# SSD diagonal block: per-head packing of the split operand in the matmuls, decay exponent moved to the Scalar engine, and a matching evacuation

A Trainium2 kernel in Tile, reviewed for correctness before it was run.

## The reference

~~~python
import math
import jax, jax.numpy as jnp
from jax import lax
import numpy as np
D_MODEL = 2048
BATCH = 1
SEQ = 512
DEPTH = 2
N_MIXERS = 2
NORM_EPS = 1e-6
ATT_HEADS = 16
ATT_HEAD_DIM = 128
ATT_WIDTH = ATT_HEADS * ATT_HEAD_DIM
IDX_HEADS = 16
IDX_HEAD_DIM = 64
TOPK_MAX = 256
Q_BLOCK = 128
A_IN = 4 * ATT_WIDTH + IDX_HEADS * IDX_HEAD_DIM + IDX_HEAD_DIM + IDX_HEADS
REL_BUCKETS = 32
REL_MAX_DIST = 128
SSM_EXPAND = 2
SSM_INNER = SSM_EXPAND * D_MODEL
SSM_HEAD_DIM = 64
SSM_HEADS = SSM_INNER // SSM_HEAD_DIM
SSM_GROUPS = 8
SSM_STATE = 128
SSM_CONV = 4
SSM_CHUNK = 128
SSM_CONV_CH = SSM_INNER + 2 * SSM_GROUPS * SSM_STATE
B_IN = SSM_INNER + SSM_CONV_CH + SSM_HEADS
N_A_LAYERS = (DEPTH + N_MIXERS - 1) // N_MIXERS
N_B_LAYERS = DEPTH // N_MIXERS
kernel_name = "hybrid_dsa_ssd_interleaved"
def rmsnorm(x, w):
    xf = x.astype(jnp.float32)
    y = xf * lax.rsqrt(jnp.mean(xf * xf, axis=-1, keepdims=True) + NORM_EPS)
    return (y * w.astype(jnp.float32)).astype(x.dtype)
def rel_bucket(n):
    n = jnp.maximum(n, 0)
    max_exact = REL_BUCKETS // 2
    nf = jnp.maximum(n, 1).astype(jnp.float32)
    large = max_exact + (jnp.log(nf / max_exact) / math.log(REL_MAX_DIST / max_exact)
                         * (REL_BUCKETS - max_exact)).astype(jnp.int32)
    large = jnp.minimum(large, REL_BUCKETS - 1)
    return jnp.where(n < max_exact, n, large)
def dsa_mixer(h, w_in, w_out, rel_bias):
    b, s, _ = h.shape
    proj = h @ w_in
    sizes = [ATT_WIDTH, ATT_WIDTH, ATT_WIDTH, ATT_WIDTH, IDX_HEADS * IDX_HEAD_DIM, IDX_HEAD_DIM, IDX_HEADS]
    offs = list(np.cumsum(sizes)[:-1])
    q, k, v, g, iq, ik, iw = jnp.split(proj, offs, axis=-1)
    q = q.reshape(b, s, ATT_HEADS, ATT_HEAD_DIM)
    k = k.reshape(b, s, ATT_HEADS, ATT_HEAD_DIM)
    v = v.reshape(b, s, ATT_HEADS, ATT_HEAD_DIM)
    iq = iq.reshape(b, s, IDX_HEADS, IDX_HEAD_DIM)
    iw = iw * (IDX_HEADS ** -0.5 * IDX_HEAD_DIM ** -0.5)
    topk = min(TOPK_MAX, s // 4)
    nblk = s // Q_BLOCK
    pos = jnp.arange(s, dtype=jnp.int32)
    scale = ATT_HEAD_DIM ** -0.5
    def blockify(a):
        return jnp.moveaxis(a.reshape(b, nblk, Q_BLOCK, *a.shape[2:]), 1, 0)
    def attend_block(args):
        qb, iqb, iwb, tb = args
        dots = jnp.einsum('bqhd,bsd->bqsh', iqb, ik)
        score = jnp.einsum('bqsh,bqh->bqs', jax.nn.relu(dots), iwb).astype(jnp.float32)
        causal = pos[None, :] <= tb[:, None]
        score = jnp.where(causal[None], score, -jnp.inf)
        _, idx = lax.top_k(score, topk)
        valid = idx <= tb[None, :, None]
        k_sel = jax.vmap(lambda kb, ib: kb[ib])(k, idx)
        v_sel = jax.vmap(lambda vb, ib: vb[ib])(v, idx)
        bias = rel_bias[rel_bucket(tb[None, :, None] - idx)]
        logits = (jnp.einsum('bqhd,bqkhd->bqhk', qb, k_sel).astype(jnp.float32) * scale
                  + jnp.swapaxes(bias, -1, -2).astype(jnp.float32))
        logits = jnp.where(valid[:, :, None, :], logits, -jnp.inf)
        p = jax.nn.softmax(logits, axis=-1).astype(v.dtype)
        return jnp.einsum('bqhk,bqkhd->bqhd', p, v_sel)
    out = lax.map(attend_block, (blockify(q), blockify(iq), blockify(iw), pos.reshape(nblk, Q_BLOCK)))
    out = jnp.moveaxis(out, 0, 1).reshape(b, s, ATT_WIDTH)
    return (out * jax.nn.silu(g)) @ w_out
def segsum(a):
    t = a.shape[-1]
    cs = jnp.cumsum(a, axis=-1)
    diff = cs[..., :, None] - cs[..., None, :]
    mask = jnp.tril(jnp.ones((t, t), dtype=bool))
    return jnp.where(mask, diff, -jnp.inf)
def ssd_scan(xdt, adt, bm, cm):
    b, s, nh, p = xdt.shape
    ng, n = bm.shape[-2:]
    r = nh // ng
    c, l = s // SSM_CHUNK, SSM_CHUNK
    x_ = xdt.reshape(b, c, l, ng, r, p)
    a_ = adt.reshape(b, c, l, ng, r).transpose(0, 3, 4, 1, 2)
    b_ = bm.reshape(b, c, l, ng, n).astype(jnp.float32)
    c_ = cm.reshape(b, c, l, ng, n).astype(jnp.float32)
    a_cs = jnp.cumsum(a_, axis=-1)
    lmat = jnp.exp(segsum(a_))
    cb = jnp.einsum('bclgn,bcsgn->bgcls', c_, b_)
    y_diag = jnp.einsum('bgcls,bgrcls,bcsgrp->bclgrp', cb, lmat, x_)
    decay_states = jnp.exp(a_cs[..., -1:] - a_cs)
    states = jnp.einsum('bclgn,bgrcl,bclgrp->bcgrpn', b_, decay_states, x_)
    chunk_decay = jnp.exp(a_cs[..., -1])
    def step(carry, inp):
        st, dec = inp
        return carry * dec[..., None, None] + st, carry
    init = jnp.zeros((b, ng, r, p, n), jnp.float32)
    _, prev = lax.scan(step, init, (jnp.moveaxis(states, 1, 0), jnp.moveaxis(chunk_decay, 3, 0)))
    prev = jnp.moveaxis(prev, 0, 1)
    y_off = jnp.einsum('bclgn,bcgrpn,bgrcl->bclgrp', c_, prev, jnp.exp(a_cs))
    return (y_diag + y_off).reshape(b, s, nh, p)
def ssd_mixer(h, w_in, conv_w, conv_b, dt_bias, a_log, d_skip, norm_w, w_out):
    b, s, _ = h.shape
    proj = h @ w_in
    z = proj[..., :SSM_INNER]
    xbc = proj[..., SSM_INNER:SSM_INNER + SSM_CONV_CH]
    dt = proj[..., SSM_INNER + SSM_CONV_CH:]
    xbc = lax.conv_general_dilated(xbc, conv_w[:, None, :].astype(xbc.dtype), window_strides=(1,),
                                   padding=[(SSM_CONV - 1, 0)], dimension_numbers=('NWC', 'WIO', 'NWC'),
                                   feature_group_count=SSM_CONV_CH) + conv_b
    xbc = jax.nn.silu(xbc)
    xs = xbc[..., :SSM_INNER].reshape(b, s, SSM_HEADS, SSM_HEAD_DIM)
    gn = SSM_GROUPS * SSM_STATE
    bm = xbc[..., SSM_INNER:SSM_INNER + gn].reshape(b, s, SSM_GROUPS, SSM_STATE)
    cm = xbc[..., SSM_INNER + gn:].reshape(b, s, SSM_GROUPS, SSM_STATE)
    dt = jax.nn.softplus((dt + dt_bias).astype(jnp.float32))
    a = -jnp.exp(a_log.astype(jnp.float32))
    xf = xs.astype(jnp.float32)
    y = ssd_scan(xf * dt[..., None], dt * a, bm, cm)
    y = y + xf * d_skip.astype(jnp.float32)[:, None]
    y = y.reshape(b, s, SSM_INNER).astype(h.dtype)
    y = rmsnorm(y * jax.nn.silu(z), norm_w)
    return y @ w_out
def setup_inputs(seed: int = 0) -> dict:
    key = jax.random.key(seed)
    ks = jax.random.split(key, 16)
    f32 = jnp.float32
    x = jax.random.normal(ks[0], (BATCH, SEQ, D_MODEL), f32)
    norm_w = 1.0 + 0.02 * jax.random.normal(ks[1], (DEPTH, D_MODEL), f32)
    a_w_in = jax.random.normal(ks[2], (N_A_LAYERS, D_MODEL, A_IN), f32) * D_MODEL ** -0.5
    a_w_out = jax.random.normal(ks[3], (N_A_LAYERS, ATT_WIDTH, D_MODEL), f32) * ATT_WIDTH ** -0.5
    rel_bias = 0.5 * jax.random.normal(ks[4], (REL_BUCKETS, ATT_HEADS), f32)
    b_w_in = jax.random.normal(ks[5], (N_B_LAYERS, D_MODEL, B_IN), f32) * D_MODEL ** -0.5
    b_conv_w = jax.random.normal(ks[6], (N_B_LAYERS, SSM_CONV, SSM_CONV_CH), f32) * SSM_CONV ** -0.5
    b_conv_b = 0.01 * jax.random.normal(ks[7], (N_B_LAYERS, SSM_CONV_CH), f32)
    dt0 = jnp.exp(jax.random.uniform(ks[8], (N_B_LAYERS, SSM_HEADS), f32,
                                     math.log(1e-3), math.log(1e-1)))
    b_dt_bias = dt0 + jnp.log(-jnp.expm1(-dt0))
    b_a_log = jnp.log(jax.random.uniform(ks[9], (N_B_LAYERS, SSM_HEADS), f32, 1.0, 16.0))
    b_d = 1.0 + 0.1 * jax.random.normal(ks[10], (N_B_LAYERS, SSM_HEADS), f32)
    b_norm_w = 1.0 + 0.02 * jax.random.normal(ks[11], (N_B_LAYERS, SSM_INNER), f32)
    b_w_out = jax.random.normal(ks[12], (N_B_LAYERS, SSM_INNER, D_MODEL), f32) * SSM_INNER ** -0.5
    final_norm_w = 1.0 + 0.02 * jax.random.normal(ks[13], (D_MODEL,), f32)
    return {"x": x, "norm_w": norm_w, "a_w_in": a_w_in, "a_w_out": a_w_out, "rel_bias": rel_bias,
            "b_w_in": b_w_in, "b_conv_w": b_conv_w, "b_conv_b": b_conv_b, "b_dt_bias": b_dt_bias,
            "b_a_log": b_a_log, "b_d": b_d, "b_norm_w": b_norm_w, "b_w_out": b_w_out,
            "final_norm_w": final_norm_w}
def reference(x, norm_w, a_w_in, a_w_out, rel_bias, b_w_in, b_conv_w, b_conv_b, b_dt_bias,
              b_a_log, b_d, b_norm_w, b_w_out, final_norm_w):
    for i in range(DEPTH):
        h = rmsnorm(x, norm_w[i])
        j = i // N_MIXERS
        if i % N_MIXERS == 0:
            x = x + dsa_mixer(h, a_w_in[j], a_w_out[j], rel_bias)
        else:
            x = x + ssd_mixer(h, b_w_in[j], b_conv_w[j], b_conv_b[j], b_dt_bias[j], b_a_log[j],
                              b_d[j], b_norm_w[j], b_w_out[j])
    return rmsnorm(x, final_norm_w)
_drawn_inputs = setup_inputs
def setup_inputs(seed=0):
    import zlib
    import numpy as np
    out = dict(_drawn_inputs(seed))
    spreads = {}
    factors = {'b_conv_b': 5.589, 'b_norm_w': 4.043, 'final_norm_w': 2.774}
    for name, (base, spread) in spreads.items():
        noise = np.random.default_rng([zlib.crc32(name.encode()), seed]).standard_normal(out[name].shape)
        drawn = base * np.exp(spread * noise) if base else spread * noise
        out[name] = __import__('jax').numpy.asarray(drawn.astype(out[name].dtype))
    for name, factor in factors.items():
        out[name] = (out[name] * factor).astype(out[name].dtype)
    return out
~~~

## The kernel before

This version passed the check below.

Parts that the change does not touch are left out, as marked.

~~~python
import math
from contextlib import ExitStack
import numpy as np
import concourse.bass as bass
import concourse.tile as tile
from concourse import mybir
from concourse._compat import with_exitstack
F32 = mybir.dt.float32
F32R = mybir.dt.float32r
AF = mybir.ActivationFunctionType
ALU = mybir.AluOpType
AX = mybir.AxisListType.X
P = 128
S = 512
D = 2048
KD = D // P
NB = S // P
HA = 16
HI = 64
TOPK = 128
EPS = 1e-6
INNER = 4096
KI = INNER // P
HB = 64
G = 8
STATE = 128
LEAD = 3
HOP = 2
WARM = 12
NEG = -1e30
FILL = -1e37
GONE = -3e38
C_NW0, C_NW1, C_FW, C_BNW, C_CW, C_CB, C_D = 0, 16, 32, 48, 80, 272, 320
NCOLS = 352
@with_exitstack
def kernel_body(
    ctx: ExitStack,
    tc: tile.TileContext,
    xT: bass.AP,
    wa: bass.AP,
# ... lines 41 to 51 left out
):
    nc = tc.nc
    ve, sc, te, gp, sy = nc.vector, nc.scalar, nc.tensor, nc.gpsimd, nc.sync
    const = ctx.enter_context(tc.tile_pool(name="const", bufs=1))
    raw_pool = ctx.enter_context(tc.tile_pool(name="raw", bufs=3))
    slots = ctx.enter_context(tc.tile_pool(name="slots", bufs=86))
    small = ctx.enter_context(tc.tile_pool(name="small", bufs=24))
    banks = ctx.enter_context(tc.tile_pool(name="banks", bufs=8, space=bass.MemoryType.PSUM))
    dram = ctx.enter_context(tc.tile_pool(name="dram", bufs=1, space=bass.MemoryType.DRAM))
    ctx.enter_context(tc.manual_schedule())
    def T(name, dt=F32):
        return slots.tile([P, S], dt, tag="u", name=name)
    def SM(name, n=4):
        return small.tile([P, 4], F32, tag="sm", name=name)[:, :n]
    def PS(name):
        return banks.tile([P, S], F32, tag="s", name=name)
    def f(ap):
        return ap.bitcast(F32)
    def mul(out, a, b):
        ve.tensor_tensor(out=out, in0=a, in1=b, op=ALU.mult)
    def add(out, a, b):
        ve.tensor_tensor(out=out, in0=a, in1=b, op=ALU.add)
    def sub(out, a, b):
        ve.tensor_tensor(out=out, in0=a, in1=b, op=ALU.subtract)
    def split(hi, lo, src):
        sc.copy(out=hi, in_=src)
        yield HOP
        sub(lo, src, f(hi))
    def split_scaled(name, src, col):
        hi, lo = T(name + "h", F32R), T(name + "l", F32R)
        sc.activation(out=hi, in_=src, func=AF.Copy, scale=col)
        yield HOP
        ve.scalar_tensor_tensor(out=lo, in0=src, scalar=col, in1=f(hi), op0=ALU.mult, op1=ALU.subtract)
        return hi, lo
    ones = const.tile([P, P], F32, name="ones")
    ve.memset(ones, 1.0)
    warm = PS("warm")
    for _ in range(WARM):
        te.matmul(warm[:, :P], ones, ones, start=True, stop=True)
    cols = const.tile([P, NCOLS], F32, name="cols")
    heads = const.tile([HB, 2], F32, name="heads")
    sy.dma_start(out=cols, in_=cols_in)
    ve.tensor_scalar(out=cols[:, C_CW:C_D], in0=cols[:, C_CW:C_D], scalar1=0.5, scalar2=None, op0=ALU.mult)
    def col(base, k):
        return cols[:, base + k : base + k + 1]
    ident = const.tile([P, P], F32, name="ident")
    tri = const.tile([P, P], F32, name="tri")
    cmax = const.tile([P, P], F32, name="cmax")
    m0 = const.tile([P, P], F32, name="m0")
    ve.memset(cmax, 3e38)
    ve.memset(m0, 0.0)
    gp.affine_select(out=ident, in_=ones, pattern=[[1, P]], compare_op=ALU.is_equal, fill=0.0,
                     base=0, channel_multiplier=-1)
    gp.affine_select(out=tri, in_=ones, pattern=[[1, P]], compare_op=ALU.is_ge, fill=0.0,
                     base=0, channel_multiplier=-1)
    gp.affine_select(out=cmax, in_=cmax, pattern=[[-1, P]], compare_op=ALU.is_ge, fill=FILL,
                     base=0, channel_multiplier=1)
    gp.affine_select(out=m0, in_=m0, pattern=[[-1, P]], compare_op=ALU.is_ge, fill=NEG,
                     base=0, channel_multiplier=1)
    rbc = const.tile([P, S], F32, name="rbc")
    rcol = const.tile([P, 4], F32, name="rcol")
    qscale = const.tile([P, 4], F32, name="qscale")
    iwc = const.tile([P, NB, HA], F32, name="iwc")
    dt_tok = const.tile([P, NB, HB], F32, name="dt_tok")
    naloc = const.tile([P, NB, HB], F32, name="naloc")
    dtd = const.tile([P, 2, HB], F32, name="dtd")
    negA = const.tile([HB, 1], F32, name="negA")
    threads = []
    now = [0]
    def spawn(gen, delay=1):
        threads.append([now[0] + delay, gen])
    def run(gen):
        if gen is not None:
            spawn(gen, 0)
            step_threads()
    def step_threads():
        for th in list(threads):
            while th[0] <= now[0]:
                try:
                    th[0] = now[0] + max(next(th[1]) or 1, 1)
                except StopIteration:
                    threads.remove(th)
                    break
    class Dense:
        def __init__(self, src, ncol, nk, operand, evac, t0=0, t1=S, packed=False, early=None,
                     order=None, keep=(), given=None):
            self.order = list(order or range(nk // 4))
            self.keep, self.given = keep, given
            self.src, self.ncol, self.nk, self.operand, self.evac = src, ncol, nk, operand, evac
            self.t0, self.t1, self.packed, self.early = t0, t1, packed, early
            self.raw = {}
            self.w = {}
        def load(self, c, eng=sy):
            r = raw_pool.tile([P, 16 * P], F32, tag="raw", name="raw")
            src = self.src if self.nk == 16 else self.src[c]
            eng.dma_start(out=r[:, : 16 * self.ncol], in_=src.rearrange("p k j -> p (k j)"))
            n = 4 * self.ncol
            for u in range(4):
                self.raw[4 * c + u] = r[:, u * n : (u + 1) * n]
        def load_unit(self, u, eng):
            r = T("rawu")
            eng.dma_start(out=r, in_=self.src[:, 4 * u : 4 * u + 4].rearrange("p k j -> p (k j)"))
            self.raw[u] = r
        def split_hi(self, u):
# ... lines 156 to 158 left out
            if self.packed:
                w = T("wp", F32R).rearrange("p (k j) -> p k j", k=4)
                self.w[u] = [w[:, :, : self.ncol], w[:, :, self.ncol : 2 * self.ncol], w[:, :, : 2 * self.ncol]]
            else:
                self.w[u] = [T(nm, F32R)[:, :n].rearrange("p (k j) -> p k j", k=4) for nm in ("wh", "wl")]
            sc.copy(out=self.w[u][0], in_=self.raw[u].rearrange("p (k j) -> p k j", k=4))
        def split_lo(self, u):
            if self.given and u in self.given.keep:
                return
            hi, lo = self.w[u][:2]
            sub(lo, self.raw.pop(u).rearrange("p (k j) -> p k j", k=4), f(hi))
        def mm(self, u, kk):
            first = u == self.order[0] and kk == 0
            if first:
                self.acc = PS("acc")
            ts, m = slice(self.t0, self.t1), self.ncol
            out = self.acc[:, : self.t1 - self.t0]
            held = self.given.w if self.given and u in self.given.keep else self.w
            w = [a[:, kk] for a in held[u]]
            k = 4 * u + kk
            xh, xl = self.operand(k)
            last = u == self.order[-1] and kk == 3
            if self.packed:
                te.matmul(out[: 2 * m], w[2], xh[:, ts], start=first, stop=last, skip_group_check=True)
                te.matmul(out[:m], w[0], xl[:, ts], start=False, stop=last, skip_group_check=True)
            else:
                te.matmul(out[:m], w[0], xh[:, ts], start=first, stop=False)
                te.matmul(out[:m], w[0], xl[:, ts], start=False, stop=False)
                te.matmul(out[:m], w[1], xh[:, ts], start=False, stop=last)
            if kk == 3 and u not in self.keep:
                del held[u]
            if last:
                run(self.evac(out if self.packed else out[:m]))
    class TokenMajor:
        given, early = None, None
# ... lines 194 to 196 left out
        def load(self, c, eng=sy):
            r = raw_pool.tile([P, 16 * P], F32, tag="raw", name="raw")
# ... lines 199 to 201 left out
        def split_hi(self, u):
            self.w[u] = [T("wh", F32R), T("wl", F32R)]
            sc.copy(out=self.w[u][0], in_=self.raw[u])
        def split_lo(self, u):
            sub(self.w[u][1], self.raw.pop(u), f(self.w[u][0]))
        def mm(self, u, b):
            if u == 0 and b == 0:
                self.acc = [PS("acc") for _ in range(NB)]
            wh, wl = self.w[u]
            xh, xl = self.operand(u)
            bs, out = slice(b * P, (b + 1) * P), self.acc[b]
            te.matmul(out, xh[:, bs], wh, start=u == 0, stop=False)
            te.matmul(out, xh[:, bs], wl, start=False, stop=False)
            te.matmul(out, xl[:, bs], wh, start=False, stop=u == 15)
            if b == NB - 1:
                del self.w[u]
            if u == 15:
# ... lines 219 to 231 left out
    def rms_chain(acc, count, want_cols, done):
        ss = PS("ss")
        for b in range(NB):
            te.matmul(ss[:, b : b + 1], acc[:, b * P : (b + 1) * P], ones[:, 0:1], start=True, stop=True)
        r = yield from rsqrt_cols(ss[:, :4], count)
        yield 4
        bc = PS("bc")
        for b in range(NB):
            te.matmul(bc[:, b * P : (b + 1) * P], r[:, b : b + 1].to_broadcast([P, P]), ident,
                      start=True, stop=True)
# ... lines 242 to 244 left out
        if done:
            done()
    def rsqrt_cols(ss, count):
        n = ss.shape[1]
        v, r, t = SM("v", n), SM("r", n), SM("t", n)
        ve.tensor_scalar(out=v, in0=ss, scalar1=1.0 / count, scalar2=EPS, op0=ALU.mult, op1=ALU.add)
        sc.activation(out=t, in_=v, func=AF.Sqrt)
        yield HOP
        ve.reciprocal(out=r, in_=t)
        mul(t, v, r)
        mul(t, t, r)
        ve.tensor_scalar(out=t, in0=t, scalar1=-0.5, scalar2=1.5, op0=ALU.mult, op1=ALU.add)
        mul(r, r, t)
        return r
    class SquareSum:
        def __init__(self):
            self.acc = None
        def push(self, x):
            q = T("sq")
            sc.activation(out=q, in_=x, func=AF.Square)
            yield HOP
            if self.acc is None:
                self.acc = q
            else:
                add(self.acc, self.acc, q)
    xf, xhl = {}, {}
    def load_x(k, eng):
        xf[k] = T("x")
        eng.dma_start(out=xf[k], in_=xT[k])
    def prep_x(k):
        xhl[k] = yield from split_scaled("x", xf[k], col(C_NW0, k))
    opA = lambda k: xhl[k]
    sum0 = SquareSum()
# ... lines 278 to 285 left out
    bias_scr = dram.tile([HA, P * 385], F32, name="bias_scr")
# ... lines 287 to 364 left out
    def topk_thread(i, w):
        s = score.pop(i)
        for r in range(TOPK // 8):
            m8 = small.tile([P, 8], F32, tag="m8", name="m8")
# ... lines 369 to 382 left out
    def evac_g(h):
        def go(ps):
            s = T("silug")
            yield from silu_from(ps, s)
            if h in o_wait:
                o = o_wait.pop(h)
                mul(o, o, s)
                og[h] = o
# ... lines 391 to 418 left out
    def head_thread(h):
        qh, ql = qhl.pop(h)
        kh, kl = khl.pop(h)
        bias = bias_t.pop(h)
        la, lb, lc = T("la"), T("lb"), T("lc")
        prob = {3: la, 0: lb[:, :P], 2: lb[:, P:], 1: lc[:, : 2 * P]}
        for grp in ((3,), (2, 0), (1,)):
            ps = PS("sps")
            for i in grp:
                w = (i + 1) * P
                o = ps[:, P:] if i == 2 else ps[:, :w]
                qs = slice(i * P, w)
                te.matmul(o, qh[:, qs], kh[:, :w], start=True, stop=False)
                te.matmul(o, qh[:, qs], kl[:, :w], start=False, stop=False)
                te.matmul(o, ql[:, qs], kh[:, :w], start=False, stop=True)
            yield 2
            for i in grp:
                w = (i + 1) * P
                o = ps[:, P:] if i == 2 else ps[:, :w]
                l = prob[i]
                nm, sm = SM("nm", 1), SM("sm", 1)
                ve.scalar_tensor_tensor(out=l[:, :w], in0=o, scalar=qscale[:, i : i + 1],
                                        in1=(sel[i][:, :w] if i else m0), op0=ALU.mult, op1=ALU.add)
                if i:
                    add(l[:, w - 2 * P : w], l[:, w - 2 * P : w], bias)
                else:
                    add(l[:, :P], l[:, :P], bias[:, P:])
                yield 1
                ve.tensor_reduce(out=nm, in_=l[:, :w], op=ALU.max, axis=AX, negate=True)
                yield 1
                sc.activation(out=l[:, :w], in_=l[:, :w], func=AF.Exp, bias=nm, accum_out=sm)
                yield HOP
                ve.reciprocal(out=sm, in_=sm)
                ve.tensor_scalar(out=l[:, :w], in0=l[:, :w], scalar1=sm, scalar2=None, op0=ALU.mult)
            yield 1
        yield 2
        pt = {}
        for grp in ((0,), (1, 3), (2,)):
            ps = PS("ptp")
            n = 0
            hi, lo = T("pth", F32R), T("ptl", F32R)
            for j in grp:
                for i in range(j, NB):
                    te.transpose(ps[:, n + (i - j) * P : n + (i - j + 1) * P],
                                 prob[i][:, j * P : (j + 1) * P], ident)
                w = (NB - j) * P
                pt[j] = (hi[:, n : n + w], lo[:, n : n + w])
                n += w
            yield 2
            yield from split(hi[:, :n], lo[:, :n], ps[:, :n])
            yield 1
        yield 3
        o = PS("av")
        for j in range(NB):
            hs = slice((h % 4) * P, (h % 4 + 1) * P)
            vh, vl = vhl[h // 4, j]
            ph, pl = pt[j]
            te.matmul(o[:, j * P :], vh[:, hs], ph, start=j == 0, stop=False, skip_group_check=True)
            te.matmul(o[:, j * P :], vh[:, hs], pl, start=False, stop=False, skip_group_check=True)
            te.matmul(o[:, j * P :], vl[:, hs], ph, start=False, stop=j == NB - 1, skip_group_check=True)
            if h % 4 == 3:
                del vhl[h // 4, j]
        res = T("og")
        yield 2
        if h in silu_g:
            mul(res, o, silu_g.pop(h))
            og[h] = res
        else:
            sc.copy(out=res, in_=o)
            o_wait[h] = res
    def og_convert_thread():
        for h in range(HA):
            while h not in og:
                yield 1
            x = og.pop(h)
            hi, lo = T("ogh", F32R), T("ogl", F32R)
            yield from split(hi, lo, x)
            oghl[h] = (hi, lo)
        sel.clear()
    x1_scr = dram.tile([KD, P, S], F32, name="x1_scr")
# ... lines 499 to 503 left out
    def evac_oa(j):
        def go(ps):
            x1 = xres.pop(j)
            add(x1, x1, ps)
            sy.dma_start(out=x1_scr[j], in_=x1)
            if j + 2 < KD:
                res_load(xT, j + 2)
            if j < KD - 1:
                yield 1
            x1hl[j] = yield from split_scaled("x1", x1, col(C_NW1, j))
            yield from sum1.push(x1)
            if j == KD - 1:
# ... lines 516 to 518 left out
    r_scr = dram.tile([HB, 768], F32, name="r_scr")
    dt_ready = [False]
    def evac_dt(ps):
        H = slice(0, HB)
        v, v2 = T("dtv")[H], T("dtl")[H]
        sc.copy(out=v2, in_=ps[HB:])
        yield HOP
        add(v, v2, ps[H])
        mul(v, v, rbc[H])
        yield 2
        ve.tensor_scalar(out=v, in0=v, scalar1=heads[:, 0:1], scalar2=None, op0=ALU.add)
        a, u, z, w, pz = T("a")[H], T("uu")[H], T("z")[H], T("w")[H], T("pz")[H]
        yield 1
        sc.activation(out=a, in_=v, func=AF.Abs)
        yield 1
        sc.activation(out=u, in_=a, func=AF.Exp, scale=-1.0)
        yield HOP
        ve.tensor_scalar(out=z, in0=u, scalar1=2.0, scalar2=None, op0=ALU.add)
        for c in range(2 * NB):
            yield 2
            ve.reciprocal(out=w[:, c * 64 : (c + 1) * 64], in_=z[:, c * 64 : (c + 1) * 64])
        yield 2
        mul(z, u, w)
        mul(w, z, z)
        yield 2
        ve.tensor_scalar(out=pz, in0=w, scalar1=1.0 / 15, scalar2=1.0 / 13, op0=ALU.mult, op1=ALU.add)
        for c in (11, 9, 7, 5, 3, 1):
            mul(pz, pz, w)
            ve.tensor_scalar(out=pz, in0=pz, scalar1=1.0 / c, scalar2=None, op0=ALU.add)
            yield 3
        mul(pz, pz, z)
        ve.tensor_scalar(out=v, in0=v, scalar1=0.0, scalar2=None, op0=ALU.max)
        yield 3
        dt = T("dt")[H]
        ve.scalar_tensor_tensor(out=dt, in0=pz, scalar=2.0, in1=v, op0=ALU.mult, op1=ALU.add)
        sc.activation(out=negA, in_=heads[:, 1:2], func=AF.Exp)
        yield HOP
        ve.tensor_scalar(out=negA, in0=negA, scalar1=-1.0, scalar2=None, op0=ALU.mult)
        ad, one = a, u
        ve.tensor_scalar(out=ad, in0=dt, scalar1=negA, scalar2=None, op0=ALU.mult)
        ve.memset(one, 1.0)
        yield 3
        scans = []
        for c in range(NB):
            t = T("scan")[H]
            n = S - c * P
            ve.tensor_tensor_scan(out=t[:, :n], data0=one[:, :n], data1=ad[:, c * P :], initial=0.0,
                                  op0=ALU.mult, op1=ALU.add)
            scans.append(t)
            yield 2
        r0, r1, r2, r3 = scans
        for o, src in ((0, r0[:, : 2 * P]), (256, r2[:, : 2 * P]), (512, r1[:, :P]), (640, r3[:, :P])):
            sy.dma_start(out=r_scr[:, o : o + src.shape[1]], in_=src)
        yield 8
        pt = PS("dtp")
        for c in range(NB):
            te.transpose(pt[:, c * HB : (c + 1) * HB], dt[:, c * P : (c + 1) * P], ident[H, H])
            te.transpose(pt[:, 256 + c * HB : 256 + (c + 1) * HB], scans[c][:, :P], ident[H, H])
        yield 2
        ve.tensor_copy(out=dt_tok, in_=pt[:, :256].rearrange("p (c h) -> p c h", h=HB))
        ve.tensor_scalar(out=naloc, in0=pt[:, 256:].rearrange("p (c h) -> p c h", h=HB), scalar1=-1.0, scalar2=None,
                         op0=ALU.mult)
        end = PS("end")
        for c, last in ((0, 2 * P - 1), (1, P - 1)):
            te.matmul(end[:, c * HB : (c + 1) * HB], scans[c][:, last : last + 1].to_broadcast([HB, P]), ident[H, H],
                      start=True, stop=True)
        yield 2
        ve.tensor_tensor(out=dtd, in0=end[:, : 2 * HB].rearrange("p (c h) -> p c h", h=HB), in1=naloc[:, :2], op=ALU.add)
        yield 1
        sc.activation(out=dtd, in_=dtd, func=AF.Exp)
        yield HOP
        ve.tensor_tensor(out=dtd, in0=dtd, in1=dt_tok[:, :2], op=ALU.mult)
        dt_ready[0] = True
    opB = lambda k: x1hl[k]
    bhl, chl, cbt, state_in, xs, xdt, yoff, decay, bcl = {}, {}, {}, {}, {}, {}, {}, {}, {}
    zs, yy, yg, yghl = {}, {}, {}, {}
    def conv_silu(ps, ct, out):
        rw, hh = T("rw"), T("hh")
        mul(rw, ps, rbc)
        yield 1
        sc.activation(out=hh, in_=rw, func=AF.Identity, scale=col(C_CW, 4 * ct + 3), bias=col(C_CB, ct))
        yield HOP
        for d in (1, 2, 3):
            ve.scalar_tensor_tensor(out=hh[:, d:], in0=rw[:, : S - d], scalar=col(C_CW, 4 * ct + 3 - d),
                                    in1=hh[:, d:], op0=ALU.mult, op1=ALU.add)
            yield 1
        t = rw
        sc.activation(out=t, in_=hh, func=AF.Tanh)
        yield HOP
        ve.scalar_tensor_tensor(out=out, in0=t, scalar=1.0, in1=hh, op0=ALU.add, op1=ALU.mult)
    def evac_bc(g, which):
        def go(ps):
            v = T("bcv")
            yield from conv_silu(ps, (KI if which is bhl else KI + G) + g, v)
            hi, lo = T("bch", F32R), T("bcl", F32R)
            yield 1
            yield from split(hi, lo, v)
            which[g] = (hi, lo, v)
            if which is chl:
                spawn(cb_thread(g), 11)
        return go
    def cb_thread(g):
        bh, bl, bv = bhl.pop(g)
        ch, cl, _ = chl.pop(g)
        cba, cbb = T("cba"), T("cbb")
        pa, pb = PS("cpa"), PS("cpb")
        for s, pp in ((0, pa[:, :256]), (2, pa[:, 256:]), (1, pb[:, :P]), (3, pb[:, P:256])):
            ss = slice(s * P, (s + 1) * P)
            ls = slice(s * P, (s // 2 + 1) * 256)
            te.matmul(pp, bh[:, ss], ch[:, ls], start=True, stop=False)
            te.matmul(pp, bh[:, ss], cl[:, ls], start=False, stop=False)
            te.matmul(pp, bl[:, ss], ch[:, ls], start=False, stop=True)
            if s == 2:
                yield 1
        for s in range(2):
            te.transpose(pb[:, 256 + s * P : 256 + (s + 1) * P], bv[:, s * P : (s + 1) * P], ident)
        yield 2
        cut = lambda a: a.rearrange("p (e l) -> p e l", l=P)
        tri2 = tri[:, None, :].to_broadcast([P, 2, P])
        ve.tensor_tensor(out=cut(cba)[:, 0:4:2], in0=cut(pa)[:, 0:4:2], in1=tri2, op=ALU.mult)
        sc.copy(out=cut(cba)[:, 1:4:2], in_=cut(pa)[:, 1:4:2])
        yield 1
        ve.tensor_tensor(out=cut(cbb)[:, :2], in0=cut(pb)[:, :2], in1=tri2, op=ALU.mult)
        bth, btl = T("bth", F32R)[:, :256], T("btl", F32R)[:, :256]
        yield from split(bth, btl, pb[:, 256:])
        cbt[g] = [cba[:, :256], cba[:, 256:], cbb[:, :256]]
        state_in[g] = (bth, btl, ch, cl)
# ... lines 646 to 649 left out
            xs[p] = v
        return go
    def evac_z(p):
        def go(ps):
            v = T("zs")
            yield from silu_from(ps, v)
            zs[p] = v
            yield from try_yg(p)
        return go
    yg_scr = dram.tile([KI, P, S], F32, name="yg_scr")
    sum2 = SquareSum()
    SPILL = 24
    def try_yg(p):
        if p in zs and p in yy:
            y = yy.pop(p)
            mul(y, y, zs.pop(p))
            if p < SPILL:
                sy.dma_start(out=yg_scr[p], in_=y)
                yg[p] = None
            else:
                yg[p] = y
            yield 1
            yield from sum2.push(y)
    def bc_load(p):
        ts = []
        for m in range(3):
            t = T("bc")
            src = r_scr[2 * p : 2 * p + 2, 256 * m : 256 * (m + 1)]
            sy.dma_start(out=t.rearrange("p (e l) -> p e l", e=2), in_=src[None].to_broadcast([P, 2, 256]))
            ts.append(t)
        bcl[p] = ts
    heads2 = lambda a: a.rearrange("p (c e d) -> p c e d", e=2, d=64)
    def xdt_make(p, d2):
        ps = PS("xst")
        for c in range(NB):
            te.transpose(ps[:, c * P : (c + 1) * P], xs[p][:, c * P : (c + 1) * P], ident)
        v, hi, lo = T("xdt"), T("xdh", F32R), T("xdl", F32R)
        hs = slice(2 * p, 2 * p + 2)
        yield 2
        ve.tensor_tensor(out=heads2(v), in0=heads2(ps), in1=dt_tok[:, :, hs, None].to_broadcast([P, NB, 2, 64]),
                         op=ALU.mult)
        ve.tensor_tensor(out=heads2(d2), in0=heads2(ps[:, :256]),
                         in1=dtd[:, :, hs, None].to_broadcast([P, 2, 2, 64]), op=ALU.mult)
        yield 1
        yield from split(hi, lo, v)
        xdt[p] = (hi, lo)
    def pairs_thread(p):
        bth, btl, ch, cl = state_in[p // 4]
        d2 = T("xd2")
        for e in range(2):
            yield from xdt_make(p + e, d2[:, 256 * e : 256 * e + 256])
        hi, lo = T("xd2h", F32R), T("xd2l", F32R)
        yield from split(hi, lo, d2)
        yield 8
        st = PS("st")[:, :256]
        blk = lambda a, s: a.rearrange("p (e c d) -> p c e d", e=2, c=2)[:, s]
        for s in range(2):
            ss = slice(s * P, (s + 1) * P)
            te.matmul(st, bth[:, ss], blk(hi, s), start=s == 0, stop=False)
            te.matmul(st, bth[:, ss], blk(lo, s), start=False, stop=False)
            te.matmul(st, btl[:, ss], blk(hi, s), start=False, stop=s == 1)
        sh, sl = T("sth", F32R)[:, :256], T("stl", F32R)[:, :256]
        yield 2
        yield from split(sh, sl, st)
        yield 5
        yo = PS("yo")
        for e in range(2):
            o, es = yo[:, 256 * e : 256 * e + 256], slice(e * P, (e + 1) * P)
            te.matmul(o, sh[:, es], ch[:, 256:], start=True, stop=False)
            te.matmul(o, sh[:, es], cl[:, 256:], start=False, stop=False)
            te.matmul(o, sl[:, es], ch[:, 256:], start=False, stop=True)
        t = T("yo")
        yield 2
        sc.copy(out=t, in_=yo)
        for e in range(2):
            yoff[p + e] = t[:, 256 * e : 256 * e + 256]
    BLOCK = (0, 2, None)
    def m_make(p, m):
        t = bcl[p][m]
        t3 = t.rearrange("p (e l) -> p e l", e=2)
        cb = cbt[p // 4][m]
        if m == 1:
            ex = T("ex")[:, :256]
            for e in range(2):
                r = slice(64 * e, 64 * e + 64)
                sc.activation(out=ex[r], in_=t3[r, e], func=AF.Exp)
            decay[p] = ex
            yield 1
        for e in range(2):
            parts = ((0, 256, BLOCK[m]),) if m < 2 else ((0, P, 1), (P, 256, 3))
            for a, b, s in parts:
                ve.tensor_scalar(out=t3[:, e, a:b], in0=t3[:, e, a:b], scalar1=naloc[:, s, 2 * p + e : 2 * p + e + 1],
                                 scalar2=0.0, op0=ALU.add, op1=ALU.min)
        yield 1
        sc.activation(out=t, in_=t, func=AF.Exp)
        yield HOP
        ve.tensor_tensor(out=t3, in0=t3, in1=cb[:, None, :].to_broadcast([P, 2, 256]), op=ALU.mult)
        hi, lo = T("mh", F32R), T("ml", F32R)
        yield 1
        yield from split(hi, lo, t)
        yield 8
        while m_next[0] != (p, m):
            yield 1
        yield from m_mul(p, m, hi, lo)
    yps = {}
    m_next = [(0, 0)]
    def m_mul(p, m, hi, lo):
        m_next[0] = (p, m + 1) if m < 2 else (p + 1, 0)
        if m == 0:
            yps[p] = (PS("yx"), PS("yl"))
        yx, yl = yps[p]
        xh, xl = xdt[p]
        two = lambda a: a.rearrange("p (e l) -> p e l", e=2)
        if m < 2:
            todo = [(BLOCK[m], yl if m else yx, hi, lo, True, False)]
        else:
            todo = [(1, two(yx)[:, :, P:], two(hi)[:, :, :P], two(lo)[:, :, :P], False, True),
                    (3, two(yl)[:, :, P:], two(hi)[:, :, P:], two(lo)[:, :, P:], False, True)]
        for s, out, mh, ml, first, last in todo:
            ss = slice(s * P, (s + 1) * P)
            te.matmul(out, xh[:, ss], mh, start=first, stop=False, skip_group_check=True)
            te.matmul(out, xh[:, ss], ml, start=False, stop=False, skip_group_check=True)
            te.matmul(out, xl[:, ss], mh, start=False, stop=last, skip_group_check=True)
        if m == 2:
            v = T("yy")
            while p not in yoff:
                yield 1
            yield 2
            x = xs.pop(p)
            del yps[p]
            late = slice(256, 512)
            mul(v[:, late], yoff.pop(p), decay.pop(p))
            ve.scalar_tensor_tensor(out=v[:, late], in0=x[:, late], scalar=col(C_D, p), in1=v[:, late],
                                    op0=ALU.mult, op1=ALU.add)
            yield 1
            for e in range(2):
                r, es = slice(64 * e, 64 * e + 64), slice(256 * e, 256 * e + 256)
                ve.scalar_tensor_tensor(out=v[r, :256], in0=x[r, :256], scalar=col(C_D, p)[r], in1=yx[r, es],
                                        op0=ALU.mult, op1=ALU.add)
                add(v[r, late], v[r, late], yl[r, es])
                yield 1
            yy[p] = v
            xdt.pop(p)
            bcl.pop(p)
            yield from try_yg(p)
    PACE = 11
    def ssd_thread():
        while not dt_ready[0]:
            yield 1
        bc_load(0)
        due = 0
        for p in range(KI):
            if p % 2 == 0 and p not in started:
                while p + 1 not in xs or p // 4 not in state_in:
                    yield 1
                started.add(p)
                spawn(pairs_thread(p), 0)
            if p + 1 < KI:
                bc_load(p + 1)
            while p not in xdt:
                yield 1
            for m in range(3):
                while now[0] < due:
                    yield 1
                due = now[0] + PACE
                spawn(m_make(p, m), 0)
                if p % 2 == 1 and m == 0 and p + 2 in xs and p + 1 < KI and (p + 1) // 4 in state_in:
                    started.add(p + 1)
                    spawn(pairs_thread(p + 1), 0)
            if p % 4 == 3 and p // 4 > 0:
                cbt.pop(p // 4 - 1)
                state_in.pop(p // 4 - 1)
    started = set()
    opO = lambda k: yghl[k]
    ygr = {}
    def yg_reload(p):
        if yg[p] is None:
            ygr[p] = T("ygr")
            sy.dma_start(out=ygr[p], in_=yg_scr[p])
        else:
            ygr[p] = yg[p]
    def yg_convert(p):
        yghl[p] = yield from split_scaled("yg", ygr.pop(p), col(C_BNW, p))
    x2 = {}
    sum3 = SquareSum()
    def residual_ob(t, ps, j, ts):
        mul(t, ps, rbc[:, ts])
        add(t, t, xres[j][:, ts])
    def evac_ob(j):
        def go(ps):
            t = PS("x2p") if j >= KD - 5 else T("x2")
            residual_ob(t, ps, j, slice(0, S))
            del xres[j]
            if j + 2 < KD:
                res_load(x1_scr, j + 2)
            yield 1
            yield from sum3.push(t)
            sc.activation(out=t, in_=t, func=AF.Copy, scale=col(C_FW, j))
            x2[j] = t
        return go
    def evac_last(half):
        def go(ps):
            j = KD - 1
            ts = slice(256 * half, 256 * half + 256)
            if half == 0:
                x2[j] = T("x2")
            t = x2[j][:, ts]
            residual_ob(t, ps, j, ts)
            q = T("sq")[:, :256]
            sc.activation(out=q, in_=t, func=AF.Square)
            sc.activation(out=t, in_=t, func=AF.Copy, scale=col(C_FW, j))
            yield HOP if half else 6
            ss = PS("ss")
            for b in range(2):
                c = slice(ts.start + b * P, ts.start + (b + 1) * P)
                te.matmul(ss[:, b : b + 1], sum3.acc[:, c], ones[:, 0:1], start=True, stop=False)
                te.matmul(ss[:, b : b + 1], q[:, b * P : (b + 1) * P], ones[:, 0:1], start=False, stop=True)
            r = yield from rsqrt_cols(ss[:, :2], D)
            yield 1 if half else 6
            bc = PS("bc")
            for b in range(2):
                te.matmul(bc[:, b * P : (b + 1) * P], r[:, b : b + 1].to_broadcast([P, P]), ident,
                          start=True, stop=True)
            rf = T("rf")[:, :256]
            sc.copy(out=rf, in_=bc[:, :256])
            yield 1
            for j in range(0, KD, 2):
                o = T("out")
                for e in range(2):
                    mul(o[:, 256 * e : 256 * e + 256], x2[j + e][:, ts], rf)
                sy.dma_start(out=outT[j : j + 2, :, ts].rearrange("j p l -> p j l"),
                             in_=o.rearrange("p (j l) -> p j l", j=2))
# ... lines 882 to 885 left out
    EARLY_TILES = 5
    for t in range(8):
        dense(wa[t], P, 16, opA, evac_iq(t), t0=P, early=t if t < EARLY_TILES else None)
        if t == EARLY_TILES - 1:
            for u in range(4):
# ... lines 891 to 907 left out
    for j in range(KD):
        dense(wao[j], P, 16, lambda k: oghl[k], evac_oa(j))
    u_b = mark()
    dense(wbd, HB, 16, opB, evac_dt, packed=True)
    zi = 0
    for g in range(G):
# ... lines 914 to 929 left out
    u_end = mark()
    at_unit(40, lambda: spawn(bias_setup(), 0))
    at_unit(17, lambda: spawn(square_x(), 0))
    at_unit(u_fill_a, lambda: spawn(og_convert_thread(), 0))
    at_unit(u_out_a - 2, lambda: [res_load(xT, j) for j in range(2)])
    at_unit(u_b - 4, lambda: sy.dma_start(out=heads, in_=heads_in))
    at_unit(u_b, lambda: spawn(ssd_thread(), 1))
    EARLY = 18
    def convert_thread():
# ... lines 939 to 1031 left out
def kernel(**inputs):
# ... lines 1033 to 1066 left out
    args = [nc.dram_tensor(n, x.shape, _mybir.dt.from_np(x.dtype), kind="ExternalInput").ap()
            for n, x in arrays.items()]
    args.append(nc.dram_tensor("out_0_dram", (KD, P, S), F32, kind="ExternalOutput").ap())
# ... lines 1070 to 1075 left out
~~~

## The change

The change cuts TensorE work in the SSD diagonal product. Each head's high and low float32r halves of `xdt` now share one 128-column stationary tile, so two matmuls per head and block replace three that also computed unused cross-head products, and streamed columns per `m` fall from 1536 to 1024. Each head accumulates all 512 positions in its own PSUM bank, and VectorE adds the high and low row halves on the way out. The clamp of the decay exponent moves from VectorE to ScalarE, as a Relu with scale -1 and bias `aloc` followed by Exp with scale -1.

~~~diff
--- before.py
+++ after.py
@@ -112,9 +112,9 @@
     rcol = const.tile([P, 4], F32, name="rcol")
     qscale = const.tile([P, 4], F32, name="qscale")
     iwc = const.tile([P, NB, HA], F32, name="iwc")
     dt_tok = const.tile([P, NB, HB], F32, name="dt_tok")
-    naloc = const.tile([P, NB, HB], F32, name="naloc")
+    aloc = const.tile([P, NB, HB], F32, name="aloc")
     dtd = const.tile([P, 2, HB], F32, name="dtd")
     negA = const.tile([HB, 1], F32, name="negA")
     threads = []
     now = [0]
@@ -575,16 +575,16 @@
             te.transpose(pt[:, c * HB : (c + 1) * HB], dt[:, c * P : (c + 1) * P], ident[H, H])
             te.transpose(pt[:, 256 + c * HB : 256 + (c + 1) * HB], scans[c][:, :P], ident[H, H])
         yield 2
         ve.tensor_copy(out=dt_tok, in_=pt[:, :256].rearrange("p (c h) -> p c h", h=HB))
-        ve.tensor_scalar(out=naloc, in0=pt[:, 256:].rearrange("p (c h) -> p c h", h=HB), scalar1=-1.0, scalar2=None,
-                         op0=ALU.mult)
+        ve.tensor_copy(out=aloc, in_=pt[:, 256:].rearrange("p (c h) -> p c h", h=HB))
         end = PS("end")
         for c, last in ((0, 2 * P - 1), (1, P - 1)):
             te.matmul(end[:, c * HB : (c + 1) * HB], scans[c][:, last : last + 1].to_broadcast([HB, P]), ident[H, H],
                       start=True, stop=True)
         yield 2
-        ve.tensor_tensor(out=dtd, in0=end[:, : 2 * HB].rearrange("p (c h) -> p c h", h=HB), in1=naloc[:, :2], op=ALU.add)
+        ve.tensor_tensor(out=dtd, in0=end[:, : 2 * HB].rearrange("p (c h) -> p c h", h=HB), in1=aloc[:, :2],
+                         op=ALU.subtract)
         yield 1
         sc.activation(out=dtd, in_=dtd, func=AF.Exp)
         yield HOP
         ve.tensor_tensor(out=dtd, in0=dtd, in1=dt_tok[:, :2], op=ALU.mult)
@@ -682,18 +682,24 @@
     def xdt_make(p, d2):
         ps = PS("xst")
         for c in range(NB):
             te.transpose(ps[:, c * P : (c + 1) * P], xs[p][:, c * P : (c + 1) * P], ident)
-        v, hi, lo = T("xdt"), T("xdh", F32R), T("xdl", F32R)
+        v = T("xdt")
         hs = slice(2 * p, 2 * p + 2)
         yield 2
         ve.tensor_tensor(out=heads2(v), in0=heads2(ps), in1=dt_tok[:, :, hs, None].to_broadcast([P, NB, 2, 64]),
                          op=ALU.mult)
         ve.tensor_tensor(out=heads2(d2), in0=heads2(ps[:, :256]),
                          in1=dtd[:, :, hs, None].to_broadcast([P, 2, 2, 64]), op=ALU.mult)
         yield 1
-        yield from split(hi, lo, v)
-        xdt[p] = (hi, lo)
+        st = [T("xdhl", F32R) for _ in range(2)]
+        part = lambda e, lo: st[e].rearrange("p (c h d) -> p c h d", h=2, d=64)[:, :, lo ^ e]
+        for e in range(2):
+            sc.copy(out=part(e, 0), in_=heads2(v)[:, :, e])
+        yield HOP
+        for e in range(2):
+            sub(part(e, 1), heads2(v)[:, :, e], f(part(e, 0)))
+        xdt[p] = st
     def pairs_thread(p):
         bth, btl, ch, cl = state_in[p // 4]
         d2 = T("xd2")
         for e in range(2):
@@ -737,12 +743,12 @@
             yield 1
         for e in range(2):
             parts = ((0, 256, BLOCK[m]),) if m < 2 else ((0, P, 1), (P, 256, 3))
             for a, b, s in parts:
-                ve.tensor_scalar(out=t3[:, e, a:b], in0=t3[:, e, a:b], scalar1=naloc[:, s, 2 * p + e : 2 * p + e + 1],
-                                 scalar2=0.0, op0=ALU.add, op1=ALU.min)
-        yield 1
-        sc.activation(out=t, in_=t, func=AF.Exp)
+                sc.activation(out=t3[:, e, a:b], in_=t3[:, e, a:b], func=AF.Relu, scale=-1.0,
+                              bias=aloc[:, s, 2 * p + e : 2 * p + e + 1])
+            yield 1
+        sc.activation(out=t, in_=t, func=AF.Exp, scale=-1.0)
         yield HOP
         ve.tensor_tensor(out=t3, in0=t3, in1=cb[:, None, :].to_broadcast([P, 2, 256]), op=ALU.mult)
         hi, lo = T("mh", F32R), T("ml", F32R)
         yield 1
@@ -755,40 +761,41 @@
     m_next = [(0, 0)]
     def m_mul(p, m, hi, lo):
         m_next[0] = (p, m + 1) if m < 2 else (p + 1, 0)
         if m == 0:
-            yps[p] = (PS("yx"), PS("yl"))
-        yx, yl = yps[p]
-        xh, xl = xdt[p]
-        two = lambda a: a.rearrange("p (e l) -> p e l", e=2)
+            yps[p] = (PS("y0"), PS("y1"))
+        ys = yps[p]
         if m < 2:
-            todo = [(BLOCK[m], yl if m else yx, hi, lo, True, False)]
+            todo = [(BLOCK[m], 256 * m, 0, 256, m == 0, False)]
         else:
-            todo = [(1, two(yx)[:, :, P:], two(hi)[:, :, :P], two(lo)[:, :, :P], False, True),
-                    (3, two(yl)[:, :, P:], two(hi)[:, :, P:], two(lo)[:, :, P:], False, True)]
-        for s, out, mh, ml, first, last in todo:
-            ss = slice(s * P, (s + 1) * P)
-            te.matmul(out, xh[:, ss], mh, start=first, stop=False, skip_group_check=True)
-            te.matmul(out, xh[:, ss], ml, start=False, stop=False, skip_group_check=True)
-            te.matmul(out, xl[:, ss], mh, start=False, stop=last, skip_group_check=True)
+            todo = [(1, P, 0, P, False, False), (3, 256 + P, P, P, False, True)]
+        for s, o, a, n, first, last in todo:
+            for e in range(2):
+                x = xdt[p][e][:, s * P : (s + 1) * P]
+                out = ys[e][:, o : o + n]
+                te.matmul(out, x, hi[:, 256 * e + a : 256 * e + a + n], start=first, stop=False,
+                          skip_group_check=True)
+                te.matmul(out, x, lo[:, 256 * e + a : 256 * e + a + n], start=False, stop=last,
+                          skip_group_check=True)
         if m == 2:
             v = T("yy")
             while p not in yoff:
                 yield 1
-            yield 2
             x = xs.pop(p)
             del yps[p]
             late = slice(256, 512)
-            mul(v[:, late], yoff.pop(p), decay.pop(p))
-            ve.scalar_tensor_tensor(out=v[:, late], in0=x[:, late], scalar=col(C_D, p), in1=v[:, late],
-                                    op0=ALU.mult, op1=ALU.add)
-            yield 1
+            t = yoff.pop(p)
+            mul(t, t, decay.pop(p))
+            yield 2
             for e in range(2):
-                r, es = slice(64 * e, 64 * e + 64), slice(256 * e, 256 * e + 256)
-                ve.scalar_tensor_tensor(out=v[r, :256], in0=x[r, :256], scalar=col(C_D, p)[r], in1=yx[r, es],
+                r, q = slice(64 * e, 64 * e + 64), slice(64 - 64 * e, 128 - 64 * e)
+                ve.scalar_tensor_tensor(out=v[r], in0=x[r], scalar=col(C_D, p)[r], in1=ys[e][r],
                                         op0=ALU.mult, op1=ALU.add)
-                add(v[r, late], v[r, late], yl[r, es])
-                yield 1
+                yield 1
+                add(v[r], v[r], ys[e][q])
+                yield 1
+            add(v[:, late], v[:, late], t)
+            yield 1
             yy[p] = v
             xdt.pop(p)
             bcl.pop(p)
             yield from try_yg(p)
~~~

## The check

The check is the build for the chip, then a run in the instruction-level simulator with its race detector on. The run must end, and the outputs must be finite and agree with the reference within bounds. The ways it can end:

A. it passes
B. a data race: two accesses to the same memory (SBUF, PSUM or DRAM) that nothing orders, a PSUM bank conflict among them
C. a semaphore race: a wait that different increments can meet, or an increment or clear that is not ordered with a wait and can change what the wait sees
D. deadlock or hang: instructions wait on each other for ever, whether the build finds the cycle, the simulator stops, or the run times out
E. NaN or inf turns up in an output or on the way
F. wrong values: finite, but they differ from the reference by more than the check allows
G. a read of memory that was never written or still holds another tile's data, or an access out of bounds
H. the build refuses the kernel: no space, an operand or instruction that the hardware rules do not allow, or a check of the builder such as low-precision accumulation
I. the chip stops the program with an error

## The review, before the run

**PSUM written-bits (least trust).** `yps[p] = (PS("y0"), PS("y1"))` gives each head one bank. Only the `m == 0` high-part matmul has `start=True`, and it writes columns 0..255. Columns 256..511 are first touched at `m == 1` with `start=False`.

This is right only if that start clears the written-bits of the whole bank. The Trainium skill's PSUM page says it does: the cleared region is the full 2 KiB bank over the quadrants written, and M=128 covers all four. So the first `m == 1` matmul overwrites, and its `lo` partner adds. At `m == 2`, columns 128..255 and 384..511 already hold set bits and accumulate. `m_next` forces the order 0, 1, 2, and no other group uses the bank meanwhile. Stop is set only on the last region, but the old `yx[:, :, :P]` never saw a stop either, and `skip_group_check=True` is kept.

**Row layout.** `part(e, lo)` selects `h = lo ^ e`. Head 0 has high in rows 0..63 and low in 64..127; head 1 is reversed. The evacuation reads `ys[e][r]` with r = 64e.. (high) and `ys[e][q]` with q = 64-64e.. (low). Both match. The four parts cover 4×2×64 = 512 columns of each `st[e]`, so no byte is unwritten.

**Block indices.** For `m` 0 and 1: s = 0 and 2, output at 0 and 256, moving slice `256*e : 256*e+256`. For `m == 2`: s=1 writes 128..255 from moving columns 0..127; s=3 writes 384..511 from 128..255. This agrees with the r1 and r3 placement in `r_scr`.

**Cross-partition add.** `add(v[r], v[r], ys[e][q])` starts its inputs at different partitions, 0 and 64. One is SBUF and one PSUM. The skill's VectorE page says the start-partition refusal and the hang condition compare SBUF inputs only. There is also only one PSUM tensor input. Legal.

**Decay algebra.** relu(aloc − r), then exp of its negative, equals exp(min(r − aloc, 0)). `dtd` becomes `end - aloc` through `ALU.subtract`, with `end` as in0. The signs are consistent. For `m == 1`, `ex` reads `t3` earlier in ScalarE program order than the in-place Relu.

**Off-diagonal term.** `mul(t, t, decay.pop(p))` updates one 256-column half of the shared `yo` tile; the other half belongs to the neighbouring pair. `decay[p]` is set during `m == 1`. `v[r]` is fully written for both heads before `add(v[:, late], v[:, late], t)`.

**Banks.** Both y banks are now live from `m == 0`; formerly `yl` took its bank at its first write, 12 steps later. The last read is about 5 steps after the `m == 2` matmuls, and the next pair starts about 11 steps after them, so pairs do not overlap. Two y banks, one for `pairs_thread`, two for `cb_thread` and at most two dense accumulators make 7 of 8.

**Slots.** `xdt` still holds two tiles per pair, and `hi`, `lo`, `yy` and `yo` are unchanged in number. `m_make` is one step longer and the evacuation two. That adds little pressure on 86 slots, though the exact peak is in omitted code.

**Ordering.** `xdt[p]` is published after the `sub` calls, and `ssd_thread` waits for it. Emission order puts each writer before its reader, and the framework generates the semaphores. No manual semaphore is added.

**Numerics.** The low×low product is now included, so precision does not fall.

Remaining doubts are the implicit clearing of the upper half-bank, and omitted scheduling code that might assume a fixed step for the last `yg`, which now arrives about 3 steps later.

A 0.76, B 0.02, C 0.01, D 0.05, E 0.01, F 0.05, G 0.03, H 0.06, I 0.01.

Forecast: A.

## The result

The version passed the check. It also gave the right result on a Trainium2 chip.

## An earlier try

An earlier version of this change produced NaN or inf:

~~~text
NonfiniteError: dt.float32@bc_9873_set:[[512, 128], [1, 256]]_acted has 83 nonfinite elements, 0.2532958984375%
~~~

From that version to this one:

~~~diff
--- before.py
+++ after.py
@@ -107,19 +107,19 @@
     gp.affine_select(out=cmax, in_=cmax, pattern=[[-1, P]], compare_op=ALU.is_ge, fill=FILL,
                      base=0, channel_multiplier=1)
     gp.affine_select(out=m0, in_=m0, pattern=[[-1, P]], compare_op=ALU.is_ge, fill=NEG,
                      base=0, channel_multiplier=1)
     rbc = const.tile([P, S], F32, name="rbc")
     rcol = const.tile([P, 4], F32, name="rcol")
     qscale = const.tile([P, 4], F32, name="qscale")
     iwc = const.tile([P, NB, HA], F32, name="iwc")
     dt_tok = const.tile([P, NB, HB], F32, name="dt_tok")
-    naloc = const.tile([P, NB, HB], F32, name="naloc")
+    aloc = const.tile([P, NB, HB], F32, name="aloc")
     dtd = const.tile([P, 2, HB], F32, name="dtd")
     negA = const.tile([HB, 1], F32, name="negA")
     threads = []
     now = [0]
     def spawn(gen, delay=1):
         threads.append([now[0] + delay, gen])
     def run(gen):
         if gen is not None:
             spawn(gen, 0)
@@ -570,26 +570,26 @@
         for o, src in ((0, r0[:, : 2 * P]), (256, r2[:, : 2 * P]), (512, r1[:, :P]), (640, r3[:, :P])):
             sy.dma_start(out=r_scr[:, o : o + src.shape[1]], in_=src)
         yield 8
         pt = PS("dtp")
         for c in range(NB):
             te.transpose(pt[:, c * HB : (c + 1) * HB], dt[:, c * P : (c + 1) * P], ident[H, H])
             te.transpose(pt[:, 256 + c * HB : 256 + (c + 1) * HB], scans[c][:, :P], ident[H, H])
         yield 2
         ve.tensor_copy(out=dt_tok, in_=pt[:, :256].rearrange("p (c h) -> p c h", h=HB))
-        ve.tensor_scalar(out=naloc, in0=pt[:, 256:].rearrange("p (c h) -> p c h", h=HB), scalar1=-1.0, scalar2=None,
-                         op0=ALU.mult)
+        ve.tensor_copy(out=aloc, in_=pt[:, 256:].rearrange("p (c h) -> p c h", h=HB))
         end = PS("end")
         for c, last in ((0, 2 * P - 1), (1, P - 1)):
             te.matmul(end[:, c * HB : (c + 1) * HB], scans[c][:, last : last + 1].to_broadcast([HB, P]), ident[H, H],
                       start=True, stop=True)
         yield 2
-        ve.tensor_tensor(out=dtd, in0=end[:, : 2 * HB].rearrange("p (c h) -> p c h", h=HB), in1=naloc[:, :2], op=ALU.add)
+        ve.tensor_tensor(out=dtd, in0=end[:, : 2 * HB].rearrange("p (c h) -> p c h", h=HB), in1=aloc[:, :2],
+                         op=ALU.subtract)
         yield 1
         sc.activation(out=dtd, in_=dtd, func=AF.Exp)
         yield HOP
         ve.tensor_tensor(out=dtd, in0=dtd, in1=dt_tok[:, :2], op=ALU.mult)
         dt_ready[0] = True
     opB = lambda k: x1hl[k]
     bhl, chl, cbt, state_in, xs, xdt, yoff, decay, bcl = {}, {}, {}, {}, {}, {}, {}, {}, {}
     zs, yy, yg, yghl = {}, {}, {}, {}
     def conv_silu(ps, ct, out):
@@ -738,24 +738,24 @@
             ex = T("ex")[:, :256]
             for e in range(2):
                 r = slice(64 * e, 64 * e + 64)
                 sc.activation(out=ex[r], in_=t3[r, e], func=AF.Exp)
             decay[p] = ex
             yield 1
         for e in range(2):
             parts = ((0, 256, BLOCK[m]),) if m < 2 else ((0, P, 1), (P, 256, 3))
             for a, b, s in parts:
-                sc.activation(out=t3[:, e, a:b], in_=t3[:, e, a:b], func=AF.Exp,
-                              bias=naloc[:, s, 2 * p + e : 2 * p + e + 1])
-            yield 1
-        yield 1
-        ve.scalar_tensor_tensor(out=t3, in0=t3, scalar=1.0, in1=cb[:, None, :].to_broadcast([P, 2, 256]),
-                                op0=ALU.min, op1=ALU.mult)
+                sc.activation(out=t3[:, e, a:b], in_=t3[:, e, a:b], func=AF.Relu, scale=-1.0,
+                              bias=aloc[:, s, 2 * p + e : 2 * p + e + 1])
+            yield 1
+        sc.activation(out=t, in_=t, func=AF.Exp, scale=-1.0)
+        yield HOP
+        ve.tensor_tensor(out=t3, in0=t3, in1=cb[:, None, :].to_broadcast([P, 2, 256]), op=ALU.mult)
         hi, lo = T("mh", F32R), T("ml", F32R)
         yield 1
         yield from split(hi, lo, t)
         yield 8
         while m_next[0] != (p, m):
             yield 1
         yield from m_mul(p, m, hi, lo)
     yps = {}
     m_next = [(0, 0)]
~~~

## Why

**Exponent (decided by the earlier try).** The scan in `r_scr` is a running sum of negative terms. Above the diagonal, where l < s, `r - aloc` is positive and grows with s - l.

The earlier try ran Exp first, with bias `naloc`, and clamped afterwards with `op0=ALU.min`. The tool stopped on an activation output of 128 by 256 with 83 nonfinite elements; 83 of 32768 is the printed 0.2533 percent. That width is a part with `m < 2`, since the parts of `m == 2` are 128 wide. On paper the later min would have turned inf into 1, and `tri` zeroes those places in `cb`, but the inf already existed on the way.

The present version clamps before it exponentiates. `func=AF.Relu, scale=-1.0, bias=aloc[...]` gives max(aloc − r, 0), which is never negative. `sc.activation(out=t, in_=t, func=AF.Exp, scale=-1.0)` therefore gives at most 1. The largest exponent is 0, whatever the data. A sign slip, such as bias −aloc, would give finite wrong decays (not run).

**Raw read before the in-place Relu.** For `m == 1`, `ex[r]` is computed from `t3[r, e]` earlier in the code than the Relu that overwrites `t3`. The framework orders read before write. Swapped, `decay[p]` would be the exponential of the clamped values (not run).

**PSUM accumulation.** Each head owns one bank: `PS("y0"), PS("y1")`. The only start is `m == 0` on the first matmul per head, over columns 0..255. Columns 256..511 are first written at `m == 1` without start. The Trainium skill's PSUM page says that a first matmul clears the written-bits of the whole 2 KiB bank in the quadrants it writes. The `m == 1` high matmul therefore overwrites, and its low partner adds.

At `m == 2` the bits of 128..255 and 384..511 are set, so both blocks add. `while m_next[0] != (p, m)` keeps the order. Keeping the old start on every `m < 2` would have cleared the bits of 0..255 at `m == 1`. Block 1 would then have overwritten block 0's sum in 128..255 (not run).

**Row halves.** `lo ^ e` puts head 0's high rows at 0..63 and head 1's at 64..127. The evacuation adds `ys[e][r]` and `ys[e][q]`, and the two slices cover both halves for either head. Using `r` twice would double one half and lose the other (not run). The swap itself decides only which half is added first, so dropping it should change no more than rounding (not run).

**The cross-partition add.** `add(v[r], v[r], ys[e][q])` pairs SBUF rows with PSUM rows from the other half. The build accepted it, and the result was right in the simulator and on the chip.

**Publication and reuse.** `xdt[p] = st` follows both `sub` calls, and the two `part` views of each tile fill its 512 columns. `mul(t, t, decay.pop(p))` writes only the pair's own half of the shared `yo` tile.

**Not settled.** The pass shows that 8 banks and 86 slots suffice; the peak use of either is not shown. The earlier try's printed difference leaves the packing and the bank layout alone, but its report concerns the exponent and says nothing about them. Of the runs shown, those of the final version are the ones that test them.

## On a chip

A simulator pass by itself leaves open whether the silicon clears the written-bits of the upper half of each y bank on a start that writes only the lower half, and whether the adds across partition halves behave as modelled. Here the result states that the kernel was also right on a Trainium2 chip, which closes both for that run. No timing is shown, so whether the change is faster is open.

## The review in hindsight

The forecast was right. The deciding step was the written-bits argument: one start per bank, the second half claimed by overwrite at `m == 1`, and accumulation onto another block's sum only at `m == 2`, with `m_next` fixing the order.

One step was right but left a bound unsaid. "relu(aloc − r), then exp of its negative, equals exp(min(r − aloc, 0))" states that the final value is equal, and leaves unsaid that every intermediate stays finite. The earlier try's form also gives the same value on paper, min(exp(x), 1), and it failed on inf. The missing sentence was that the argument of Exp is never above 0. The low chance for E was right, but the review did not give that reason.

The count of 7 banks of 8 was an estimate over partly omitted scheduling; the pass bears out that the banks suffice, not the number.

## What to carry to other kernels

When a clamp moves across an exponential, check the range of every intermediate, not only the final value: an overflow that a later min would hide still fails a check that looks at each result. Put the clamp on the exponent: with a bound of 0, as here, Exp sees no positive argument.
When two column ranges of one PSUM bank share a single start, list for each matmul which written-bits are set beforehand in every quadrant it writes, and check that no later start falls in that bank and those quadrants before the last matmul that adds to its sums.
